# A change to a kernel

A Trainium2 kernel in raw Bass. Each change is traced through the code before it is run; then its result is given, and at the end why.

## The inputs

From the reference program:

~~~python
D_MODEL = 1024
BATCH = 1
SEQ = 256
DEPTH = 2
HEAD_DIM = 64
NA_HEADS = 8
GQA_Q_HEADS = 8
GQA_KV_HEADS = 2
GRID_W = 64
NA_WIN_ROWS = 8
NA_WIN_COLS = 16
SWA_WINDOW = 128
SWA_BLOCK = 128
ROPE_THETA = 10000.0
PEER_HEADS = 8
PEER_N_KEYS = 128
PEER_N_EXPERTS = PEER_N_KEYS * PEER_N_KEYS
PEER_TOPK = 16
PEER_KEY_DIM = 256
PEER_CHUNK = 128
N_BRANCH = 2
EPS = 1e-6
NA_WIDTH = NA_HEADS * HEAD_DIM
GQA_Q_WIDTH = GQA_Q_HEADS * HEAD_DIM
GQA_KV_WIDTH = GQA_KV_HEADS * HEAD_DIM
IN_SPLITS = (NA_WIDTH, 2 * NA_WIDTH, 3 * NA_WIDTH,
             3 * NA_WIDTH + GQA_Q_WIDTH,
             3 * NA_WIDTH + GQA_Q_WIDTH + GQA_KV_WIDTH,
             3 * NA_WIDTH + GQA_Q_WIDTH + 2 * GQA_KV_WIDTH)
IN_COLS = IN_SPLITS[-1] + N_BRANCH * D_MODEL
CTX_LEN = 256
D_MIX = D_MODEL
W_ATTN = D_MIX // 4
W_FOURIER = D_MIX // 4
W_CONV = D_MIX // 4
W_POOL = D_MIX // 4
N_Q_HEADS = W_ATTN // HEAD_DIM
N_KV_HEADS = 2
Q_PER_KV = N_Q_HEADS // N_KV_HEADS
N_FOURIER_HEADS = 4
def setup_inputs(seed=0):
    out = dict(first_inputs(seed))
    for name, value in second_inputs(seed + 1).items():
        if name != "x":
            out[name + "_2"] = value
    return out
def setup_inputs(seed=0):
    import zlib
    import numpy as np
    out = dict(_drawn_inputs(seed))
    spreads = {}
    factors = {'norm_mix': 6.101,
     'gate_bias': 8.0,
     'qk_norm': 7.759,
     'na_rpb': 3.153,
     'swa_sink': 8.0,
     'norm_ffn': 5.435,
     'g_norm1_2': 5.109,
     'g_norm2_2': 10.591,
     'q_norm_g_2': 8.0,
     'k_norm_g_2': 8.0,
     'conv_dw_b_2': 55.588,
     'conv_ln_g_2': 64.0,
     'conv_ln_b_2': 64.0,
     'pool_scale_2': 7.326}
    for name, (base, spread) in spreads.items():
        noise = np.random.default_rng([zlib.crc32(name.encode()), seed]).standard_normal(out[name].shape)
        drawn = base * np.exp(spread * noise) if base else spread * noise
        out[name] = __import__('jax').numpy.asarray(drawn.astype(out[name].dtype))
    for name, factor in factors.items():
        out[name] = (out[name] * factor).astype(out[name].dtype)
    return out
~~~

## The kernel

This version passes the check below. Parts that the changes do not touch are left out, as marked.

~~~python
import math
from contextlib import ExitStack
import numpy as np
import concourse.bass as bass
from concourse import mybir
FP32 = mybir.dt.float32
U32 = mybir.dt.uint32
ALU = mybir.AluOpType
ACT = mybir.ActivationFunctionType
AX = mybir.AxisListType
P = 128
D = 1024
KD = D // P
T = 256
TT = T // P
DEPTH = 2
# ... lines 17 to 29 left out
CONV = 31
CONV_PAD = CONV // 2
# ... lines 32 to 43 left out
MOD_PAD = P // WIDE
# ... lines 45 to 56 left out
C1, C1_N = columns([
    ("ones_d", P), ("head_mean", P), ("rot1", P), ("ident", P), ("iota16", TOPK), ("eps", 1), ("cond", 2 * KD)]
    + [(f"{n}{l}", w) for l in range(DEPTH) for n, w in (
# ... lines 60 to 63 left out
C2, C2_N = columns([(f"{n}{l}", w) for l in range(DEPTH) for n, w in (
    ("g1", KD), ("g2", KD), ("g_q", 1), ("g_k", 1), ("dw_w", 2 * CONV), ("dw_b", 2),
# ... lines 66 to 68 left out
C2_VECTORS = C2["ones_c"][0]
C2_CONTEXT = C2["rot2"][0]
# ... lines 71 to 77 left out
N_BLOCKS = -(-sum(blocks(TILES_MIX1 + TILES_CONTEXT[l]) + blocks(TILES_L2) for l in range(DEPTH)) // RING) * RING
# ... lines 79 to 94 left out
        return False
    return FFO_AT <= beat < FFO_AT + 2 * KD or FFN_AT <= beat < FFO_AT and q % 2 == 1
def last_beside(l, t):
    return max(n for n in range(t * SLOTS, (t + 1) * SLOTS) if beside(l, n))
ON_PE = [[n for n in range(PICKS) if not beside(l, n)] for l in range(DEPTH)]
PLACE = [{n: p for p, n in enumerate(ON_PE[l])} for l in range(DEPTH)]
CONTEXT_FM = (5, 6, 7, 8, 0, 1, 2, 3, 4)
# ... lines 102 to 109 stand in the diff
    beats = {}
    def put(beat, name, n=1):
        beats.setdefault(beat, []).extend([name] * n)
    if l == 0:
        put(2, "cnorm")
        for i in range(N_FM2):
            put(14 + 2 * i, "cfm")
# ... lines 117 to 144 left out
def item_table():
    at, table = 0, {}
    def add(name, n=1):
# ... lines 148 to 150 left out
    def attention(name, units, beside=None):
        for kind, p in attention_order(units // 2):
            if kind in "STO":
                add(name + kind, 2)
            elif beside:
                add(beside)
    for l in range(DEPTH):
        for name, n in (("norm", 1), ("qk", 7), ("headnorm", 7), ("val", 3), ("rot", 3)):
            add(f"{name}{l}", n)
        attention(f"att{l}", N_GATE, f"gate{l}")
        add(f"branch{l}", 8)
        for name, n in (("out", 4), ("fnorm", 1)):
            add(f"{name}{l}", n)
        for name in QUERY_ORDER:
            add(f"{name}{l}")
        context = context_items(l)
        for q in range(CONTEXT_AT[l], GROUPS):
            if q == TILE_GROUPS + Y_AT // GROUP:
                add(f"ytr{l}", 2)
            for name in context.get(q - CONTEXT_AT[l], ()):
                add(name)
        add(f"ytr{l}", 2)
    for l in range(DEPTH):
        for name, n in (("norm2_", 1), ("fm", NORMS_AFTER), ("hn2_", 3), ("fm", N_FM2 - NORMS_AFTER),
                        ("tm", TT), ("rot2_", 2)):
            add(f"{name}{l}", n)
        attention(f"attx{l}", 8)
        for name, n in (("mean", 1), ("dft", 2), ("pool", 2), ("var", 1), ("dft", 1), ("four", 2), ("plin", 2),
                        ("pw", 2), ("out2_", 8), ("fnorm2_", 1),
                        ("ffn", 2 * KF), ("ffo", 8)):
            add(f"{name}{l}", n)
# ... lines 182 to 193 left out
def program(nc, stream, consts1, consts2, x_in, ctx_in, na_bias, experts, out):
    ctx = ExitStack()
    with ctx:
# ... lines 197 to 204 left out
        key_c = sb("key_c", [P, DEPTH, T])
        val_c = sb("val_c", [P, DEPTH, TT, P])
# ... lines 207 to 213 left out
        sc_t = sb("sc_t", [P, KD, MOD_PAD])
        mod_row = sb("mod_row", [P, 2, 512])
        mods = sb("mods", [P, DEPTH, N_MOD, 2])
# ... lines 217 to 279 left out
        def lend(view, at, *shape):
            view = view[:, at:at + math.prod(shape)]
            return view.rearrange("p (a b) -> p a b", b=shape[1]) if len(shape) == 2 else view
        mod_flat = mod_row[:, :, :].rearrange("p a b -> p (a b)")
        c2_c = arena[:, lent_at:lent_at + C2_CONTEXT]
        c2_v = arena[:, spare_at:spare_at + C2_VECTORS]
        h_c = lend(lent, 0, KD, T)
        mix_c = h_c
        raw_c = lend(small, 0, 3, T)
        ca_c = lend(small, 4 * T, 2, T)
        f_c = ca_c
        cv_c = lend(small, 6 * T, 2, T)
        ab_c = lend(small, 0, TT, 2 * T)
        csq_c = lend(small, 0, 2, T)
        cs_c = lend(small, 2 * T, 2, T)
        p_c = lend(mod_flat, 0, TT, 2 * P)
        sq_c = lend(mod_flat, 0, 3, T)
        yf_c = lend(mod_flat, 2 * T, 2, T)
        prob_t_c = [lend(arena, lent_at + C2_CONTEXT, T)]
        assert C2_CONTEXT + T <= HALVES * T
        used[0] = spare_at
        glu_c = carve(2, T + 2 * CONV_PAD)
        zp_c = lend(arena, spare_at, 2, T)
        prob_c = [yf_c[:, 0, :], yf_c[:, 1, :], carve(T)]
        prob_t_c.append(carve(T))
        rs_c = [lend(small, 3 * T, T), prob_c[2], prob_t_c[1]]
        gs1_c = carve(KD)
        gs2_c = carve(KD)
        silu_c = lend(small, 6 * T, 2, T)
        key_raw_c = lend(mod_flat, 0, T)
        key_sq_c = lend(mod_flat, T, T)
        key_rs_c = lend(mod_flat, 2 * T, T)
# ... lines 312 to 321 left out
        glu = carve(2, T + 2 * CONV_PAD)
# ... lines 323 to 330 left out
        ca = carve(2, T)
        cv = carve(2, T)
        prob2 = carve(PROBS, 2 * T)
        assert used[0] <= lent_at
        c2 = arena[:, lent_at:lent_at + C2_N]
        used[0] = lent_at + C2_N
        prob2_t = carve(2, 2 * T)
        yf = carve(2, T)
        cs = carve(2, T)
        hid = carve(KF, T)
        csq = lend(small, 6 * T, 2, T)
        ab = lend(small, 0, TT, 2 * T)
        zp = lend(small, 4 * T, 2, T)
        def k1(name, l=""):
            at, n = C1[f"{name}{l}"]
            return c1[:, at:at + n] if at < C1_FIXED else lent[:, at - C1_FIXED:at - C1_FIXED + n]
        def k2(name, l="", view=c2):
            at, n = C2[f"{name}{l}"]
            return view[:, at:at + n]
        sems = {}
        def sem(name):
            if name not in sems:
                sems[name] = ctx.enter_context(nc.semaphore(name))
            return sems[name]
# ... lines 355 to 364 left out
        class Steps:
            def __init__(self, eng, name):
                self.eng, self.own, self.n = eng, f"{name}_step", {}
            def step(self, ins, name=None, last=True):
                name = name or self.own
                self.n[name] = self.n.get(name, 0) + 1
                ins.then_inc(sem(name), 1)
                if last:
                    self.eng.wait_ge(sem(name), self.n[name])
            def need(self, name, n):
                self.eng.wait_ge(sem(name), n)
            def full(self, name, j=0):
                m = ITEMS[name][j]
                self.eng.wait_ge(bank_full, m + 1)
                return work[m % 4]
            def free(self, ins, name, j=0):
                m = ITEMS[name][j]
                ins.then_inc(bank_free[m % 4], 1)
                self.eng.wait_ge(bank_free[m % 4], m // 4 + 1)
# ... lines 384 to 416 left out
        def _(sp):
# ... lines 418 to 422 left out
                for s in range(RING):
                    sp.wait_ge(block_free[s], i)
                    sp.dma_start(ring[:, s, :, :].rearrange("p a b -> p (a b)"),
                                 stream[bass.ds(i * RING + s, 1), :, :].rearrange("a p n -> p (a n)"))\
                      .then_inc(block_full[s], 16)
            copied(sp, f"ffo{DEPTH - 1}", KD - 1)
            sp.dma_start(out.rearrange("k p t -> p k t"), x1[:, :, :]).then_inc(sem("stored"), 16)
            sp.wait_ge(sem("stored"), 16)
        @block.gpsimd
        def _(pool):
            pool.memset(sc_t[:, :, :], 0.0).then_inc(sem("sc_zero"), 1)
            pool.dma_start(c1[:, :], consts1[:, 0:C1_FIXED]).then_inc(sem("c1_loaded"), 16)
            pool.dma_start(lent[:, :], consts1[:, C1_FIXED:C1_N]).then_inc(sem("lent_loaded"), 16)
            pool.memset(glu_c[:, :, :], 0.0).then_inc(sem("glu_c_zero"), 1)
            for l in range(DEPTH):
                if l:
                    copied(pool, f"ytr{l - 1}", 2 * TT - 1)
                pool.dma_start(bias1[:, :, :].rearrange("p a b -> p (a b)"), na_bias[l, :, :])\
                    .then_inc(sem("bias_loaded"), 16)
                def fetch_up(n):
                    m = l * PICKS + n
                    if m >= ROWS:
                        pool.wait_ge(rows_free[m % ROWS], m // ROWS)
                    pool.indirect_dma_start(up[:, m % ROWS, :], None, experts[2 * l + 1],
                                            bass.IndirectOffsetOnAxis(ap=expert[:, n:n + 1], axis=0))\
                        .then_inc(up_full[m % ROWS], 16)
                for n in range(PICKS):
                    if n % TOPK == 0:
                        pool.wait_ge(sem(f"picked{l}"), n // TOPK + 1)
                    if n == TOPK + ROWS // 2:
                        pool.wait_ge(bank_full, ITEMS[f"score{l}"][PEER_HEADS - 1] + 1)
                        if l == 0:
                            pool.dma_start(xc[:, :, :], ctx_in.rearrange("k p t -> p k t"))\
                                .then_inc(sem("xc_loaded"), 16)
                            pool.dma_start(c2_c, consts2[:, 0:C2_CONTEXT]).then_inc(sem("c2_c_loaded"), 16)
                        else:
                            pool.dma_start(c2_v, consts2[:, 0:C2_VECTORS]).then_inc(sem("c2_v_loaded"), 16)
                    if n == PICKS - ROWS:
                        pool.wait_ge(bank_full, ITEMS["cout" if l == 0 else "cffo"][KD - 1] + 1)
                        if l == 0:
                            pool.dma_start(lent[:, :], consts1[:, C1_FIXED:C1_N]).then_inc(sem("lent_loaded"), 16)
                        else:
                            pool.dma_start(c2, consts2[:, :]).then_inc(sem("c2_loaded"), 16)
                    if n >= ROWS:
                        pool.wait_ge(sem(f"dotted{l}"), (n - ROWS) // GROUP + 1)
                    pool.indirect_dma_start(down[:, (l * PICKS + n) % ROWS, :], None, experts[2 * l],
                                            bass.IndirectOffsetOnAxis(ap=expert[:, n:n + 1], axis=0))\
                        .then_inc(down_full[(l * PICKS + n) % ROWS], 16)
                    if n >= UP_BEHIND:
                        fetch_up(n - UP_BEHIND)
                for n in range(PICKS - UP_BEHIND, PICKS):
# ... lines 474 to 479 stand in the diff
            owed = []
            def mm(o, w, r, start=True, stop=True, inc=None, **kw):
                ins = nc.tensor.matmul(o, w, r, start=start, stop=stop, **kw)
                if inc is not None:
                    ins.then_inc(inc, 1)
                elif owed:
                    ins.then_inc(owed.pop(0), 1)
# ... lines 487 to 532 left out
            def square_sum(name, ready, ones, src, n_k, cols, piece):
                b = bank(name)
                for k in range(n_k):
                    if k % piece == 0:
                        pe.wait_ge(sem(ready), k // piece + 1)
                    mm(b[:, 0:cols], ones, src(k), k == 0, k == n_k - 1,
                       inc=bank_full if k == n_k - 1 else None)
            def transpose_to(o, src, ident, inc=None):
                ins = nc.tensor.transpose(o, src, ident)
# ... lines 542 to 583 left out
            for l in range(DEPTH):
                mod_at = [0]
                def mod_steps(n):
                    for _ in range(n):
# ... lines 588 to 591 left out
                        for c in range(WIDE):
                            mm(acc[c * MOD_PAD:(c + 1) * MOD_PAD, r * 512:(r + 1) * 512], sc_t[:, k, :], tiles(WIDE),
# ... lines 594 to 627 left out
                for j in range(3):
# ... lines 629 to 631 left out
                    src = qk1[:, 8 + 2 * j:10 + 2 * j, :].rearrange("p a b -> p (a b)")
                    mm(b[:, 0:w], k1("rot1"), src[:, 0:w], inc=bank_full)
# ... lines 634 to 713 left out
                def context_mixers():
                    kc = lambda name: k2(name, view=c2_c)
                    for beat in range(94 + 2 * KD):
# ... lines 717 to 759 left out
                                   kt == 0, kt == 1, inc=bank_full if kt else None)
                        elif beat == 61:
                            b = bank("cmean")
                            pe.wait_ge(sem("conv_c"), 2)
                            for k in range(2):
                                mm(b[:, 0:T], kc("ones_c"), cv_c[:, k, :], k == 0, k == 1, inc=bank_full if k else None)
                        elif beat in (64, 67):
                            t = (beat - 64) // 3
                            b = bank("cdft", t)
                            copied(pe, "cfm", N_FM2 - 1)
                            pe.wait_ge(sem("c2_c_loaded"), 16)
                            for a in range(2):
                                mm(b[:, a * T:(a + 1) * T], f_c[:, a, t * P:(t + 1) * P], kc("dft_d"),
                                   inc=bank_full if a else None)
                        elif beat == 73:
                            b = bank("cdft", 2)
                            copied(pe, "cdft", 1)
                            for a in range(2):
                                for t in range(TT):
                                    for part in range(2):
                                        c = (2 * t + part) * T
                                        mm(b[:, a * T:(a + 1) * T],
# ... lines 782 to 849 left out
                for t in range(TT):
# ... lines 851 to 858 left out
                            slot(n)
                        if j % GROUP == GROUP - 1 and n // GROUP >= CONTEXT_AT[l]:
                            next(context, None)
                    if t:
                        for _ in context:
                            pass
                    if l:
                        add_side(t)
                add_up(TT - 1)
                align()
            pe.wait_ge(sem("c2_loaded"), 16)
            for l in range(DEPTH):
                square_sum(f"norm2_{l}", f"sq2_{l}", k1("ones_d"), lambda k: h2[:, k, :], KD, T, 1)
                for i in range(N_FM2):
                    if i == NORMS_AFTER:
                        for j in range(3):
                            b = bank(f"hn2_{l}", j)
                            pe.wait_ge(sem(f"sq_head2_{l}"), j + 1)
                            mm(b[:, 0:T], k1("head_mean"), sq2[:, j, :], inc=bank_full)
                    group(bank(f"fm{l}", i)[:, 0:T], KD, lambda k: h2[:, k, :], True, (f"h2_{l}", 1) if i == 0 else None)
                ws = [tiles(TM_WIDE) for _ in range(KD)]
# ... lines 880 to 885 left out
                read(KD * TM_WIDE)
                for j in range(2):
                    b = bank(f"rot2_{l}", j)
                    pe.wait_ge(sem(f"qk_normed2_{l}"), 2 + j)
                    for a in range(2 - j):
                        mm(b[:, a * T:(a + 1) * T], k2("rot2"), key2[:, T:2 * T] if j else raw2[:, a, :],
                           inc=bank_full if a == 1 - j else None)
                pe.wait_ge(sem(f"keys_c{l}"), 2)
                attention(f"attx{l}", units2(), prob2, prob2_t, (f"rotated2_{l}", 2, f"tm{l}", TT - 1))
                b = bank(f"mean{l}")
                pe.wait_ge(sem(f"conv{l}"), 2)
                for k in range(2):
                    mm(b[:, 0:T], k2("ones_c"), cv[:, k, :], k == 0, k == 1, inc=bank_full if k else None)
                copied(pe, f"fm{l}", N_FM2 - 1)
                for t in range(TT):
                    b = bank(f"dft{l}", t)
                    for a in range(2):
                        mm(b[:, a * T:(a + 1) * T], f2[:, a, t * P:(t + 1) * P], k2("dft_d"),
                           inc=bank_full if a == 1 else None)
                copied(pe, f"tm{l}", TT - 1)
                pm = k2("pool")
# ... lines 907 to 916 left out
                for k in range(2):
                    mm(b[:, 0:T], k2("ones_c"), csq[:, k, :], k == 0, k == 1, inc=bank_full if k else None)
                dn = k2("dft_n")
# ... lines 920 to 964 left out
        def _(act):
            A = Steps(act, "act")
            f = nc.scalar.activation
            def attention(name, units, prob_, prob_t_, beside=None):
                def exps(u):
                    un = units[u]
                    nq, nk, s = len(un["q"]), un["nk"], u % PROBS
                    A.need(f"{name}_score", u + 1)
# ... lines 973 to 985 left out
                for p in range(len(units) // 2):
# ... lines 987 to 990 left out
                        A.free(f(prob_t_[:, u % 2, :], b[:, :], ACT.Copy), f"{name}T", u)
                    gate_of(2 * p + 1)
                    for u in pair:
                        base, nq = units[u]["base"], len(units[u]["q"])
                        b = A.full(f"{name}O", u)
                        A.free(f(units[u]["o"], b[base:base + HD, 0:nq * P], ACT.Copy), f"{name}O", u)
                    for u in pair:
                        if u + 2 * PAIRS_AHEAD < len(units):
                            exps(u + 2 * PAIRS_AHEAD)
            A.need("c1_loaded", 16)
            A.need("sc_zero", 1)
            A.step(f(sc_t[:, :, 0:2], k1("cond").rearrange("p (k s) -> p k s", s=2), ACT.Silu), "cond_silu")
            A.need("x_loaded", 16)
            for l in range(DEPTH):
                def mod_copy(r):
                    A.need(f"mod_full{l}", r + 1)
                    if r >= 2:
                        A.need(f"mod_turned{l}", r - 1)
                    A.step(f(mod_row[:, r % 2, :], acc[:, r * 512:(r + 1) * 512], ACT.Copy), f"mod_row{l}")
                for j in range(KD // 2):
                    if l:
# ... lines 1012 to 1052 left out
                def gates_of(h):
                    c = slice(h * TOPK, (h + 1) * TOPK)
                    A.need(f"logit{l}", h + 1)
                    A.step(f(expd[:, c], expd[:, c], ACT.Exp, accum_out=ssum[:, h:h + 1]), f"expd{l}")
                def weigh(q):
                    A.need(f"dotted{l}", q + 1)
                    A.need(f"gates{l}", q * GROUP // TOPK + 1)
# ... lines 1060 to 1084 left out
                def shift_c(ks, scaled, done, layer, chunk):
                    for k in ks:
                        A.need(scaled, k + 1)
# ... lines 1088 to 1099 left out
                def context_mixers():
                    for beat in range(94):
                        i, odd = divmod(beat - 17, 2)
                        unit, phase = divmod(beat - 38, 3)
                        if beat == 0:
                            A.need("xc_loaded", 16)
# ... lines 1106 to 1110 left out
                        elif 0 <= i < N_FM2 and not odd:
# ... lines 1112 to 1116 left out
                            elif n < 5:
                                A.need("glu_c", 2)
# ... lines 1119 to 1131 left out
                        elif 44 <= beat < 68 and phase == 0:
                            u = unit - 2
                            A.need("score_c", u + 1)
# ... lines 1135 to 1165 left out
                        elif beat in (82, 83):
                            g = beat - 82
                            b = A.full("cplin", g)
                            A.free(f(mix_c[:, 6 + g, :], b[:, 0:T], ACT.Identity,
                                     scale=k2("pool_scale", 0, c2_c)[:, g:g + 1]), "cplin", g)
                        elif beat == 84:
                            root_c(rnorm_f, "cvar")
                        elif beat == 88:
                            for g in range(2):
                                A.need("conv_normed_c", g + 1)
                                A.step(f(cs_c[:, g, :], cv_c[:, g, :], ACT.Silu, scale=k2("ln_g", 0, c2_c)[:, g:g + 1],
                                         bias=k2("ln_b", 0, c2_c)[:, g:g + 1]), "cs_c")
# ... lines 1178 to 1214 left out
                for q in range(GROUPS):
# ... lines 1216 to 1221 left out
                        gates_of(h + 1)
                    if (q + 1) % TILE_GROUPS == 0:
                        if l:
                            A.need(f"summed{l}", (q + 1) // TILE_GROUPS)
                        else:
                            m = l * PICKS + (q + 1) * GROUP - 1
                            act.wait_ge(rows_free[m % ROWS], m // ROWS + 1)
                        for a in range(2):
                            o = slice(a * 512, (a + 1) * 512)
                            A.step(f(y_row[:, o], y_acc[:, o], ACT.Copy), f"y_row{l}")
            A.need("c2_loaded", 16)
            for l in range(DEPTH):
                mod = mods[:, l, :, :]
                for k in range(KD):
                    if l:
                        copied(act, f"ffo{l - 1}", k)
                    else:
                        copied(act, f"ytr{DEPTH - 1}", 2 * (TT - 1) + k // 4)
                    A.step(f(h2[:, k, :], x1[:, k, :], ACT.Square), f"sq2_{l}", last=False)
                b = A.full(f"norm2_{l}")
                A.free(f(rnorm2, b[:, 0:T], ACT.Sqrt, bias=k1("eps")), f"norm2_{l}")
                if l == 0:
                    A.need("qk_normed_c", 4)
                A.step(f(key2[:, 0:T], key_c[:, l, :], ACT.Copy), f"keys_c{l}")
                A.step(f(flat(v2[:, 0:TT, :]), flat(val_c[:, l, :, :]), ACT.Copy), f"keys_c{l}")
                def shift(scaled, done, chunk):
                    for k in range(KD):
                        A.need(scaled, k + 1)
# ... lines 1250 to 1252 left out
                for i, n in enumerate(TOKEN_FM):
# ... lines 1254 to 1264 left out
                    elif n < 7:
                        A.free(f(ca[:, n - 5, :], b[:, 0:T], ACT.Copy), f"fm{l}", i)
                    else:
                        A.free(f(cv[:, n - 7, :], b[:, 0:T], ACT.Sigmoid), f"fm{l}", i)
# ... lines 1269 to 1277 left out
                for g in range(2):
                    A.step(f(csq[:, g, :], cv[:, g, :], ACT.Square), f"csq{l}")
# ... lines 1280 to 1287 left out
                for g in range(2):
                    A.need(f"conv_normed{l}", g + 1)
                    A.step(f(cs[:, g, :], cv[:, g, :], ACT.Silu, scale=k2("ln_g", l)[:, g:g + 1],
                             bias=k2("ln_b", l)[:, g:g + 1]), f"cs{l}")
# ... lines 1292 to 1294 left out
                for g in range(2):
                    b = A.full(f"plin{l}", g)
                    A.free(f(mix[:, 6 + g, :], b[:, 0:T], ACT.Identity, scale=k2("pool_scale", l)[:, g:g + 1]),
# ... lines 1298 to 1313 left out
        def _(dve):
            V = Steps(dve, "dve")
            v = nc.vector
            def stt(o, a, s, b, op0=ALU.mult, op1=ALU.mult):
                return v.scalar_tensor_tensor(o, a, s, b, op0, op1)
            def attention(name, units, prob_, taps=None):
                def score(u):
# ... lines 1321 to 1323 left out
                    if un["bias"] is not None:
                        V.free(stt(prob_[:, s, :], b[:, :], SCALE, un["bias"], ALU.mult, ALU.add), f"{name}S", u)
                    else:
                        V.free(v.tensor_scalar(prob_[:, s, :], b[:, :], SCALE, None, ALU.mult), f"{name}S", u)
                    V.step(v.tensor_reduce(mx[:, s, 0:nq], prob_[:, s, :].rearrange("p (a b) -> p a b", a=nq),
                                           AX.X, ALU.max))
                    if un["sink"] is not None:
                        V.step(v.tensor_scalar(neg_mx[:, s, 0:nq], mx[:, s, 0:nq], un["sink"], -1.0,
                                               ALU.max, ALU.mult), f"{name}_score")
                    else:
                        V.step(v.tensor_scalar(neg_mx[:, s, 0:nq], mx[:, s, 0:nq], -1.0, None, ALU.mult),
                               f"{name}_score")
                def normalise(u):
                    un = units[u]
                    nq, nk, s = len(un["q"]), un["nk"], u % PROBS
                    V.need(f"{name}_exp", sum(len(units[x]["q"]) for x in range(u + 1)))
                    if un["sink"] is not None:
                        V.step(v.tensor_tensor(total[:, s, 0:nq], total[:, s, 0:nq], sink_e[:, s, 0:nq], ALU.add))
                    V.step(v.reciprocal(total[:, s, 0:nq], total[:, s, 0:nq]))
                    for g in range(nq):
                        c = prob_[:, s, g * nk:(g + 1) * nk]
                        ins = v.tensor_scalar(c, c, total[:, s, g:g + 1], None, ALU.mult)
# ... lines 1346 to 1352 left out
                for p in range(len(units) // 2):
# ... lines 1354 to 1359 left out
                    if taps:
                        for _ in range(TAPS_PAIR):
                            next(taps, None)
            V.need("c1_loaded", 16)
            for l in range(DEPTH):
# ... lines 1365 to 1369 left out
                def mod_set(r):
                    n = WIDE * WIDE
                    V.need(f"mod_turned{l}", r + 1)
                    b = acc[:, MOD_ROUNDS * 512:(MOD_ROUNDS + 1) * 512]
                    V.step(v.tensor_tensor(mods[:, l, r * n:(r + 1) * n, :].rearrange("p (c i) s -> p c i s", c=WIDE),
                                           b.rearrange("p (i c z) -> p c i z", i=WIDE, c=WIDE)[:, :, :, 0:2],
                                           k1("b_mod", l)[:, r * n:(r + 1) * n].rearrange("p (c i) -> p c i", c=WIDE)
                                           .unsqueeze(3).broadcast_to([P, WIDE, WIDE, 2]), ALU.add), f"mod_set{l}")
                normalise_features(f"norm{l}", rnorm[:, 0:T], k1("g_mix", l), f"h_mix{l}")
                V.need("bias_loaded", 16 * (l + 1))
                V.need("lent_loaded", 16 * (l + 1))
                for h in range(NA_HEADS):
                    V.step(v.tensor_tensor(bias1[:, h, :], bias1[:, h, :], k1("na_mask"), ALU.add))
# ... lines 1383 to 1390 left out
                for j in range(3):
# ... lines 1392 to 1394 left out
                    V.free(v.tensor_tensor(rtmp[:, 0:w], b[:, 0:w], k1("sin1")[:, 0:w], ALU.mult), f"rot{l}", j)
                    V.step(v.tensor_tensor(q, q, k1("cos1")[:, 0:w], ALU.mult))
                    V.step(v.tensor_tensor(q, q, rtmp[:, 0:w], ALU.add), f"rotated{l}")
                attention(f"att{l}", units1(l), prob)
                mod_set(0)
                for j in range(4):
                    m = flat(merged[:, 2 * j:2 * j + 2, :])
                    b = V.full(f"branch{l}", 2 * j)
                    V.need(f"gated{l}", 4 * (j + 1))
                    V.free(v.tensor_tensor(m, b[:, :], flat(gates[:, 2 * j:2 * j + 2, :]), ALU.mult),
                           f"branch{l}", 2 * j)
                    b = V.full(f"branch{l}", 2 * j + 1)
                    V.free(v.tensor_tensor(mtmp[:, 0, :], b[:, :], flat(gates[:, KD + 2 * j:KD + 2 * j + 2, :]),
                                           ALU.mult), f"branch{l}", 2 * j + 1)
                    V.step(v.tensor_tensor(m, m, mtmp[:, 0, :], ALU.add), f"merged{l}")
                def add_to_residual(item):
                    for j in range(4):
                        b = V.full(item, j)
                        c = flat(x1[:, 2 * j:2 * j + 2, :])
                        V.free(v.tensor_tensor(c, b[:, :], c, ALU.add), item, j)
# ... lines 1415 to 1418 left out
                def top16(values, rest, src, indices):
                    V.step(v.max(values[:, 0:8], src))
                    V.step(v.max_index(indices[:, 0:8], values[:, 0:8], src))
                    V.step(v.match_replace(rest, values[:, 0:8], src, -3.0e38))
                    V.step(v.max(values[:, 8:16], rest))
                    V.step(v.max_index(indices[:, 8:16], values[:, 8:16], rest))
                def rank(n):
# ... lines 1426 to 1432 left out
                    V.step(v.tensor_tensor(cand[:, :, :], sv[:, 0, :].unsqueeze(2).broadcast_to([P, TOPK, TOPK]),
                                           sv[:, 1, :].unsqueeze(1).broadcast_to([P, TOPK, TOPK]), ALU.add))
# ... lines 1435 to 1444 left out
                    V.step(v.tensor_tensor(four, four, si_f[:, :, :].unsqueeze(2).broadcast_to([P, 2, TOPK, TOPK]),
                                           ALU.mult))
                    V.step(v.tensor_reduce(key, eq[:, :, :], AX.X, ALU.add))
                    yield
                    V.step(stt(expert_f, key[:, 0:TOPK], float(KEYS), key[:, TOPK:2 * TOPK], ALU.mult, ALU.add))
# ... lines 1450 to 1452 left out
                def gates_of(n):
                    c = slice(n * TOPK, (n + 1) * TOPK)
                    V.need(f"expd{l}", n + 1)
                    V.step(v.reciprocal(ssum[:, n:n + 1], ssum[:, n:n + 1]))
                    V.step(v.tensor_scalar(gate[:, c], expd[:, c], ssum[:, n:n + 1], None, ALU.mult), f"gates{l}")
                def dots(q):
                    V.need(f"tok{l}", q // TILE_GROUPS + 1)
                    for n in range(q * GROUP, (q + 1) * GROUP):
                        m = l * PICKS + n
                        V.need(f"down_full{m % ROWS}", 16 * (m // ROWS + 1))
                        row = down[:, m % ROWS, :]
                        ins = v.scalar_tensor_tensor(row, row, 1.0, tok, ALU.mult,
                                                     ALU.mult, accum_out=dot[:, n:n + 1])
                    V.step(ins, f"dotted{l}")
                def add_beside(n):
                    t, j = divmod(n, SLOTS)
                    m = l * PICKS + n
                    V.need(f"weighed{l}", n + 1)
                    V.need(f"up_full{m % ROWS}", 16 * (m // ROWS + 1))
                    if not any(beside(l, m) for m in range(t * SLOTS, n)):
                        if t:
                            V.full(f"ytr{l}", 2 * t - 1)
                        ins = v.tensor_scalar(y_side, up[:, m % ROWS, :], gel[:, n:n + 1], None, ALU.mult)
                    else:
                        ins = stt(y_side, up[:, m % ROWS, :], gel[:, n:n + 1], y_side, ALU.mult, ALU.add)
                    ins.then_inc(rows_free[m % ROWS], 1)
                    V.need(f"rows_free{m % ROWS}", m // ROWS + 1)
# ... lines 1480 to 1483 left out
                def add_up(t):
                    for a in range(2):
                        b = V.full(f"ytr{l}", 2 * t + a)
                        o = x1[:, 4 * a:4 * a + 4, t * P:(t + 1) * P]
                        V.free(v.tensor_tensor(o, b[:, :].rearrange("p (a b) -> p a b", b=P), o, ALU.add),
                               f"ytr{l}", 2 * t + a)
                def scales_c(gs, g, layer, chunk, view):
                    V.step(stt(gs.unsqueeze(2), mods[:, layer, chunk * KD:(chunk + 1) * KD, 0:1], 1.0,
                               k2(g, layer, view).unsqueeze(2), ALU.add, ALU.mult))
# ... lines 1493 to 1498 left out
                def add_gated_c(item, n, chunk):
                    b = V.full(item, n)
                    V.free(stt(xc[:, n, :], b[:, 0:T], mods[:, 0, chunk * KD + n, 0:1], xc[:, n, :], ALU.mult, ALU.add),
                           item, n)
                def convolve_c():
                    for n in range(2):
                        w = k2("dw_w", 0, c2_c)[:, n * CONV:(n + 1) * CONV]
                        o = cv_c[:, n, :]
                        for j in range(CONV):
                            src = glu_c[:, n, j:j + T]
                            if j == 0:
                                V.step(v.tensor_scalar(o, src, w[:, 0:1], k2("dw_b", 0, c2_c)[:, n:n + 1],
                                                       ALU.mult, ALU.add))
                            else:
                                V.step(stt(o, src, w[:, j:j + 1], o, ALU.mult, ALU.add),
                                       "conv_c" if j == CONV - 1 else None)
                            yield
                def context_mixers():
                    taps = convolve_c()
                    for beat in range(98 + 2 * KD):
                        unit, phase = divmod(beat - 38, 3)
                        if beat == 6:
                            V.need("c2_c_loaded", 16)
                            scales_c(gs1_c, "g1", 0, 1, c2_c)
                            scales_c(gs2_c, "g2", 0, 4, c2_c)
                        elif beat == 7:
                            inverse_c(rnorm_f, "cnorm")
                        elif 8 <= beat < 12:
                            normalise_c(range(2 * beat - 16, 2 * beat - 14), gs1_c, "hs_c")
                        elif beat in (23, 25):
                            n = (beat - 23) // 2
                            V.need("glu_c_zero", 1)
                            copied(dve, "cfm", 2 + n)
                            V.step(v.tensor_tensor(glu_c[:, n, CONV_PAD:CONV_PAD + T], ca_c[:, n, :], cv_c[:, n, :],
                                                   ALU.mult), "glu_c")
                        elif beat in (32, 34, 36):
                            j = (beat - 32) // 2
                            inverse_c(rs_c[j], "chn", j)
                            o = key_c[:, 0, :] if j == 2 else raw_c[:, j, :]
                            V.step(stt(o, raw_c[:, j, :], k2("g_k" if j == 2 else "g_q", 0, c2_c), rs_c[j]),
                                   "qk_normed_c")
                        elif 42 <= beat < 66 and phase == 1:
# ... lines 1541 to 1545 left out
                            V.free(v.tensor_scalar(prob_c[s], b[:, 0:T], SCALE, None, ALU.mult), "cS", u)
                            V.step(v.tensor_reduce(mx[:, s, 0:1], prob_c[s], AX.X, ALU.max))
                            V.step(v.tensor_scalar(neg_mx[:, s, 0:1], mx[:, s, 0:1], -1.0, None, ALU.mult), "score_c")
                        elif 46 <= beat < 70 and phase == 2:
                            u = unit - 2
                            s = u % 3
                            V.need("exp_c", u + 1)
                            V.step(v.reciprocal(total[:, s, 0:1], total[:, s, 0:1]))
                            V.step(v.tensor_scalar(prob_c[s], prob_c[s], total[:, s, 0:1], None, ALU.mult),
# ... lines 1555 to 1559 left out
                        elif beat == 86:
                            inverse_c(rnorm_f, "cvar")
                            for n in range(2):
                                V.step(v.tensor_tensor(cv_c[:, n, :], cv_c[:, n, :], rnorm_f, ALU.mult), "conv_normed_c")
                        elif beat >= 98 and beat % 2 == 0:
                            add_gated_c("cout", (beat - 98) // 2, 2)
                        if 26 <= beat < 26 + CONV:
# ... lines 1567 to 1569 left out
                def context_rest():
                    for beat in range(124):
                        j, turn = divmod(beat - FFN_AT - 5, 3)
                        if beat == 7:
                            inverse_c(rnorm_f, "cfnorm")
                        elif 8 <= beat < 12:
                            normalise_c(range(2 * beat - 16, 2 * beat - 14), gs2_c, "hsf_c")
                        elif 0 <= j < KF and turn == 0:
                            copied(dve, "cffn", 2 * j)
                            b = V.full("cffn", 2 * j + 1)
                            V.free(v.tensor_tensor(hid_c(j), silu_c[:, j % 2, :], b[:, 0:T], ALU.mult), "cffn", 2 * j + 1)
                        elif FFO_AT + 5 <= beat < FFO_AT + 5 + 2 * KD and (beat - FFO_AT) % 2:
                            add_gated_c("cffo", (beat - FFO_AT - 5) // 2, 5)
                        elif beat == 110:
                            V.need("c2_v_loaded", 16)
                            scales_c(gs1_c, "g1", 1, 1, c2_v)
                        elif beat == 112:
                            inverse_c(rnorm_f, "cknorm")
                        elif beat in (113, 114):
                            normalise_c(range(4 * beat - 452, 4 * beat - 448), gs1_c, "hsk_c")
                        elif beat == 123:
                            inverse_c(key_rs_c, "ckn")
                            V.step(stt(key_c[:, 1, :], key_raw_c, k2("g_k", 1, c2_v), key_rs_c), "qk_normed_c")
                        yield
                context = context_rest() if l else context_mixers()
                for n in range(2):
                    for _ in rank(n):
                        pass
                for q in range(GROUPS):
# ... lines 1599 to 1604 left out
                    dots(q)
                    next(ranking, None)
                    if q % TILE_GROUPS:
                        add_group(q - 1)
                    if q % TILE_GROUPS == Y_AT and q > Y_AT:
                        add_up(q // TILE_GROUPS - 1)
                    if q >= CONTEXT_AT[l]:
                        next(context, None)
                add_group(GROUPS - 1)
                add_up(TT - 1)
            V.need("c2_loaded", 16)
            for l in range(DEPTH):
                mod = mods[:, l, :, :]
                for gs, g, chunk in ((gs1, "g1", 1), (gs2, "g2", 4)):
                    V.step(stt(gs.unsqueeze(2), mod[:, chunk * KD:(chunk + 1) * KD, 1:2], 1.0, k2(g, l).unsqueeze(2),
                               ALU.add, ALU.mult))
                def normalise_tokens(item, gs, done):
                    copied(dve, item, 0)
                    V.step(v.reciprocal(rnorm2, rnorm2))
                    for k in range(KD):
                        V.step(stt(h2[:, k, :], x1[:, k, :], gs[:, k:k + 1], rnorm2), done, last=False)
                normalise_tokens(f"norm2_{l}", gs1, f"hs2_{l}")
# ... lines 1627 to 1635 stand in the diff
                            src = glu[:, n, j:j + T]
                            if j == 0:
                                V.step(v.tensor_scalar(o, src, w[:, 0:1], k2("dw_b", l)[:, n:n + 1],
                                                       ALU.mult, ALU.add))
                            else:
                                V.step(stt(o, src, w[:, j:j + 1], o, ALU.mult, ALU.add),
                                       f"conv{l}" if j == CONV - 1 else None)
                            yield
                taps = convolve()
                for _ in range(TAPS_FIRST):
                    next(taps)
                for j in range(3):
# ... lines 1648 to 1650 left out
                    V.step(stt(o, o, k2("g_k" if j == 2 else "g_q", l), rs2[:, j, :]), f"qk_normed2_{l}")
                for _ in range(TAPS_NEXT):
                    next(taps)
                for j in range(2):
# ... lines 1655 to 1658 left out
                    V.free(v.tensor_tensor(wide(rtmp2), wide(b), wide(k2("sin2")), ALU.mult), f"rot2_{l}", j)
                    V.step(v.tensor_tensor(q, q, wide(k2("cos2")), ALU.mult))
                    V.step(v.tensor_tensor(q, q, wide(rtmp2), ALU.add), f"rotated2_{l}")
                attention(f"attx{l}", units2(), prob2, taps)
                b = V.full(f"mean{l}")
                V.step(v.tensor_tensor(cv[:, 0, :], cv[:, 0, :], b[:, 0:T], ALU.subtract))
                V.free(v.tensor_tensor(cv[:, 1, :], cv[:, 1, :], b[:, 0:T], ALU.subtract), f"mean{l}")
                copied(dve, f"var{l}", 0)
                V.step(v.reciprocal(rnorm2, rnorm2))
                for n in range(2):
                    V.step(v.tensor_tensor(cv[:, n, :], cv[:, n, :], rnorm2, ALU.mult), f"conv_normed{l}")
                def add_gated(item, chunk):
                    for n in range(KD):
                        b = V.full(item, n)
                        o = x1[:, n, :]
                        V.free(stt(o, b[:, 0:T], mod[:, chunk * KD + n, 1:2], o, ALU.mult, ALU.add), item, n)
                add_gated(f"out2_{l}", 2)
                normalise_tokens(f"fnorm2_{l}", gs2, f"hsf2_{l}")
                for j in range(KF):
                    copied(dve, f"ffn{l}", 2 * j)
                    b = V.full(f"ffn{l}", 2 * j + 1)
                    V.free(v.tensor_tensor(hid[:, j, :], silu_a[:, j % 2, :], b[:, 0:T], ALU.mult),
# ... lines 1681 to 1689 left out
def stream_parts(a):
# ... lines 1691 to 1721 left out
    for l in range(DEPTH):
# ... lines 1723 to 1756 left out
    for l in range(DEPTH):
# ... lines 1758 to 1785 left out
def first_constants(a):
# ... lines 1787 to 1811 left out
    for l in range(DEPTH):
# ... lines 1813 to 1820 left out
def second_constants(a):
# ... lines 1822 to 1851 left out
    for l in range(DEPTH):
# ... lines 1853 to 1856 left out
        v[f"dw_w{l}"] = a["conv_dw_w_2"][l].T.reshape(2, P, CONV).transpose(1, 0, 2).reshape(P, 2 * CONV)
        v[f"dw_b{l}"] = per_partition(a["conv_dw_b_2"][l])
# ... lines 1859 to 1862 left out
def bias_array(rpb):
# ... lines 1864 to 1867 left out
    full = rpb[:, :, dr, dc].reshape(DEPTH, NA_HEADS, TT, P, T)
    return full.transpose(0, 3, 1, 2, 4).reshape(DEPTH, P, NA_HEADS * TT * T)
def kernel(**inputs):
# ... lines 1871 to 1873 left out
    arrays = {
        "stream": stream_array(a),
        "consts1": first_constants(a),
        "consts2": second_constants(a),
# ... lines 1878 to 1880 left out
        **{f"experts_{n}{l}": a[f"peer_{n}"][l] for l in range(DEPTH) for n in ("down", "up")},
# ... lines 1882 to 1889 left out
~~~

## The check

Each version is built for the chip and then run in the instruction-level simulator with its race detector on. The run must end, and the outputs must be finite and agree with the reference within bounds. A version can fail by a data race, a semaphore race, a deadlock, NaN or inf, wrong values, a read of memory that it has not written, or a refusal by the build. The simulator fills memory that was never written with NaN and refuses most reads of bytes that still belong to an earlier tile.

## Change 1, to the kernel above

~~~diff
--- before.py
+++ after.py
@@ -102,8 +102,8 @@
 CONTEXT_UNITS = 8
 TOKEN_FM = (5, 6, 7, 8, 0, 1, 2, 3, 4)
 NORMS_AFTER = 8
-TAPS_FIRST, TAPS_NEXT = 28, 12
-TAPS_PAIR = -(-(2 * CONV - TAPS_FIRST - TAPS_NEXT) // 4)
+TAPS_FIRST, TAPS_NEXT = 14, 7
+TAPS_PAIR = -(-(CONV - TAPS_FIRST - TAPS_NEXT) // 4)
 PAIRS_AHEAD = 2
 PROBS = 2 * (PAIRS_AHEAD + 1)
 def context_items(l):
@@ -474,6 +474,19 @@
                     fetch_up(n)
             copied(pool, f"ytr{DEPTH - 1}", 2 * TT - 1)
             pool.memset(glu[:, :, :], 0.0).then_inc(sem("glu_zero"), 1)
+            G = Steps(pool, "pool")
+            G.need("c2_loaded", 16)
+            for l in range(DEPTH):
+                w = k2("dw_w", l)[:, CONV:2 * CONV]
+                o = cv[:, 1, :]
+                G.need("glu_made", l + 1)
+                for j in range(CONV):
+                    src = glu[:, 1, j:j + T]
+                    if j == 0:
+                        G.step(nc.gpsimd.tensor_scalar(o, src, w[:, 0:1], k2("dw_b", l)[:, 1:2], ALU.mult, ALU.add))
+                    else:
+                        G.step(nc.gpsimd.scalar_tensor_tensor(o, src, w[:, j:j + 1], o, ALU.mult, ALU.add),
+                               f"conv{l}" if j == CONV - 1 else None)
         @block.tensor
         def _(pe):
             at = [0]
@@ -1627,9 +1640,10 @@
                 V.need("glu_zero", 1)
                 for n in range(2):
                     copied(dve, f"fm{l}", TOKEN_FM.index(7 + n))
-                    V.step(v.tensor_tensor(glu[:, n, CONV_PAD:CONV_PAD + T], ca[:, n, :], cv[:, n, :], ALU.mult))
+                    V.step(v.tensor_tensor(glu[:, n, CONV_PAD:CONV_PAD + T], ca[:, n, :], cv[:, n, :], ALU.mult),
+                           "glu_made" if n else None)
                 def convolve():
-                    for n in range(2):
+                    for n in range(1):
                         w = k2("dw_w", l)[:, n * CONV:(n + 1) * CONV]
                         o = cv[:, n, :]
                         for j in range(CONV):
~~~

### Trace

1. The hunks, in the diff's order.
 - Constants: `TAPS_FIRST, TAPS_NEXT` go from 28, 12 to 14, 7, and `TAPS_PAIR` is computed from `CONV` instead of `2 * CONV`.
 - Pool: after the `glu` memset, a `Steps(pool, "pool")` waits on `c2_loaded`. For each layer it waits on `glu_made`, then runs 31 taps over `glu[:, 1, :]` into `cv[:, 1, :]`. Semaphores touched are `pool_step` (new), `glu_made` (new) and `conv{l}`.
 - Vector, product: the `n == 1` product now increments `glu_made`; the `n == 0` product still increments `dve_step`.
 - Vector, `convolve`: `for n in range(1)`, so only `cv[:, 0, :]` is produced there.

2. Tap counts. `CONV` is 31, and 14 + 7 = 21 leaves 10. `-(-10 // 4)` is 3. `units2()` feeds items added by `attention(f"attx{l}", 8)`, so there are 4 pairs. Taps done after the pairs are 24, 27, 30, then 31 in the fourth, where `next(taps, None)` absorbs the end of the generator. The bare `next(taps)` calls stop at 21, so none raises StopIteration. All 31 Vector taps are emitted before `V.full(f"mean{l}")`. This closes.

3. Can the Pool read `glu` or the weights too early? The weights come from `k2("dw_w", l)`, in `c2`, and `G.need("c2_loaded", 16)` waits for the full DMA count. The centre of `glu[:, 1, :]` is written by Vector in the step that increments `glu_made`. The pads come from the Pool's own memset. That memset increments `glu_zero`, Vector executes `V.need("glu_zero", 1)` before the product, and the Pool waits for `glu_made`. The pads are therefore ordered through Vector, which also meets the Trainium skill's warning in the GPSIMD page that Pool program order alone does not order its cores. Closed by `G.need("glu_made", l + 1)`: count 1 for layer 0, 2 for layer 1, one increment per layer.

4. Does the Pool's first write of `cv[:, 1, :]` overlap earlier users? Scalar writes it as the sigmoid gate, Vector waits with `copied(dve, f"fm{l}", TOKEN_FM.index(7 + n))` and reads it in the product. The Pool's tap 0 comes after `glu_made`, which fires on completion of that read. This closes for both the write and the read.

5. Chained taps on the Pool. Taps 0 to 29 use `name=None`, so each increments `pool_step` and waits for its own count: 30 after layer 0's tap 29, 31 at layer 1's tap 0. Only the Pool increments `pool_step`. Each tap sees the previous result of `o`. Shapes are `[P, T]` with `[P, 1]` scalars, all in SBUF, so the rule that GpSimd cannot touch PSUM is met. Whether `scalar_tensor_tensor` is accepted on this engine the Trainium skill does not say; the printed lines neither refuse nor confirm it.

6. Reuse across layers. At layer 1 Vector overwrites `glu[:, 1, :]`. Is layer 0's Pool read over? Vector first passed `V.full("mean0")`, whose matmuls follow `pe.wait_ge(sem("conv0"), 2)`. If that count contains both engines' last taps, the Pool has finished. Two increments exist in total, one per engine, so the value 2 requires both. The mean matmuls and the subtracts of `cv` are ordered by the same wait.

7. The waits inside `step` on `conv{l}`. The helper keeps `self.n` per `Steps` object, then does `ins.then_inc(sem(name), 1)` and `self.eng.wait_ge(sem(name), self.n[name])`. Before the change, one object `V` issued both last taps: counts 1 and 2, both its own. Now `V` issues one with `self.n["conv0"]` = 1, and `G` issues one with its own `self.n["conv0"]` = 1. Both engines increment the one semaphore `conv0`, and both wait for it to reach 1.

8. Is there an order between those two increments? After `glu_made`, the Pool runs 31 taps guarded only by `pool_step`. Vector runs 21 taps around the head norms and rotation, then 10 during attention, guarded by `dve_step` and attention semaphores. No line makes Vector's tap 30 wait for the Pool's, or the reverse; the first common point is PE's wait for 2. So either increment can arrive first.
 - Pool first: `conv0` is 1, and Vector's later `wait_ge(conv0, 1)` passes before its own tap 30 has completed.
 - Vector first: the Pool's wait for 1 passes before the Pool's own tap 30 has completed.
 
 Whichever engine comes second has a wait that the other engine's increment meets. The same holds for `conv1`.

9. Does this spoil data? After its tap 30, Vector next reads `cv[:, 0, :]` behind `V.full(f"mean{l}")`, itself behind `conv0` at 2. The Pool next waits for `glu_made` at 2, also past that point. So the premature pass seems to let no byte be read early, and no data race or wrong value follows. The ambiguity lies in the semaphore itself: a wait for 1 whose satisfying increment is not determined.

10. Could some other printed semaphore show this pattern is tolerated? `bank_free` is incremented by several engines, but `free` waits for `m // 4 + 1`, and reuse of bank `m % 4` by a later item needs the earlier release, if PE's bank helper (left out) waits as its name suggests. `rows_free` likewise counts one release per refetch of a slot, with `pool.wait_ge(rows_free[m % ROWS], m // ROWS)` before the next fetch. Those increments are serialised, so they give no cover to `conv{l}`, whose two increments are concurrent.

11. Deadlock. The Pool needs `ytr` copied, `c2_loaded` and `glu_made`; Vector's product needs `glu_zero`, issued before any Pool wait on `glu_made`. PE needs both last taps and neither waits for PE's mean. No cycle appears.

12. Weighing. Buffers, taps and layer reuse close. The fault is the shared `conv{l}`, with a private count of 1 in `V` and in `G`, unordered on every schedule and first met in layer 0 of the second stage. Acceptance of the Pool's `scalar_tensor_tensor` is a smaller open risk at build. The forecast is a semaphore race on `conv0`.

Verdict before the run: it fails with a semaphore race (chance of passing: 17 in 100).

### Result

The version was refused by the build.

~~~text
ValueError: I-4227: Engine Pool is invalid for TensorScalarPtr instruction. Must be DVE. A scalar_tensor_tensor runs only on the Vector engine (DVE), and the compiler refuses the program. Use nc.vector.scalar_tensor_tensor
  line 1901, in kernel: program(nc, *args[:6], args[6:], out)
  line 431, in program: @block.gpsimd
  line 488, in _: G.step(nc.gpsimd.scalar_tensor_tensor(o, src, w[:, j:j + 1], o, ALU.mult, ALU.add),
~~~

## Trying a fix

Error I-4227 refuses `nc.gpsimd.scalar_tensor_tensor` on Pool, at line 488 inside `program`: the instruction must run on DVE. Change 1 added that call for taps 1 to 30; step 5 left its acceptance open. The repair keeps those taps on Pool as a `tensor_scalar` product and a `tensor_tensor` sum. They need a scratch, `hid[:, 0, :]`, first used for its own purpose in `ffn{l}`. Steps 7 and 8 found a second slip: `V` and `G` each wait for `conv{l}` at 1. With `last=False` only PE's wait for 2 remains. The change's `pool_step` and `glu_made` also draw on a limited store of semaphores. Pool steps can continue `glu_zero`, and the product `glu_c`, whose two earlier increments make Pool's counts 3 and 4.

~~~diff
--- before.py
+++ after.py
@@ -474,11 +474,12 @@
                     fetch_up(n)
             copied(pool, f"ytr{DEPTH - 1}", 2 * TT - 1)
-            pool.memset(glu[:, :, :], 0.0).then_inc(sem("glu_zero"), 1)
             G = Steps(pool, "pool")
+            G.own = "glu_zero"
+            G.step(pool.memset(glu[:, :, :], 0.0))
             G.need("c2_loaded", 16)
             for l in range(DEPTH):
                 w = k2("dw_w", l)[:, CONV:2 * CONV]
                 o = cv[:, 1, :]
-                G.need("glu_made", l + 1)
+                G.need("glu_c", l + 3)
                 for j in range(CONV):
                     src = glu[:, 1, j:j + T]
@@ -486,6 +487,7 @@
                         G.step(nc.gpsimd.tensor_scalar(o, src, w[:, 0:1], k2("dw_b", l)[:, 1:2], ALU.mult, ALU.add))
                     else:
-                        G.step(nc.gpsimd.scalar_tensor_tensor(o, src, w[:, j:j + 1], o, ALU.mult, ALU.add),
-                               f"conv{l}" if j == CONV - 1 else None)
+                        G.step(nc.gpsimd.tensor_scalar(hid[:, 0, :], src, w[:, j:j + 1], None, ALU.mult))
+                        G.step(nc.gpsimd.tensor_tensor(o, o, hid[:, 0, :], ALU.add),
+                               f"conv{l}" if j == CONV - 1 else None, last=j < CONV - 1)
         @block.tensor
         def _(pe):
@@ -1642,5 +1644,5 @@
                     copied(dve, f"fm{l}", TOKEN_FM.index(7 + n))
                     V.step(v.tensor_tensor(glu[:, n, CONV_PAD:CONV_PAD + T], ca[:, n, :], cv[:, n, :], ALU.mult),
-                           "glu_made" if n else None)
+                           "glu_c" if n else None)
                 def convolve():
                     for n in range(1):
@@ -1654,5 +1656,5 @@
                             else:
                                 V.step(stt(o, src, w[:, j:j + 1], o, ALU.mult, ALU.add),
-                                       f"conv{l}" if j == CONV - 1 else None)
+                                       f"conv{l}" if j == CONV - 1 else None, last=j < CONV - 1)
                             yield
                 taps = convolve()
~~~

The refused call is gone and the patched version has no semaphore name beyond the kernel's own. Pool alone increments `glu_zero`, each step after the last, so Vector's wait for 1 stays safe. Scalar's wait for `glu_c` at 2 lies in the first stage, before counts 3 and 4. PE's wait for 2 orders both final sums. Remaining risks are a left-out use of `hid`'s bytes or of `glu_c`, and a restriction on the Pool forms; all look small. Chance of passing: 82 in 100.

The patched version passed the check.

The run confirms that the build accepts both Pool forms and that the program passes the check; the patched version was not run on a chip. The patch cures the fault and keeps the split over two engines, but gives up the fused taps and each engine's own wait on its final tap. No run tested the `last=False` hunks or the reuse of `glu_zero` and `glu_c` alone, so their need is unproven. For the two waits on the shared `conv{l}`, a separate semaphore for the Pool's last tap, with its own wait on PE, is another form; it does nothing for the refused instruction.

## Why change 1 failed

The deciding rule is the builder's: "A scalar_tensor_tensor runs only on the Vector engine (DVE)". It is applied while the program is constructed, before any semaphore is exercised. Before the change, the taps of both channel blocks were issued through `nc.vector`, which protected them from it.

The shared `conv{l}` falls under another rule, which no run tested: for these two increments of 1, the one that a wait for 1 did not count is safe only when it is ordered after the wait or after the one that the wait counted.

On a chip. The build refuses this version, so no program exists and nothing reaches a chip.

The trace in hindsight. Step 5 stopped short. It reached the deciding line and left the acceptance of `scalar_tensor_tensor` on the Pool open. Step 12 went wrong in the weighing: it called that question "a smaller open risk at build" and forecast a semaphore race, although a refused build comes before any run.

The printed code gave a warning. The old kernel's fused operations go through `v.scalar_tensor_tensor` with `v = nc.vector`, while its printed Pool block holds memsets, DMAs and waits. That is a hint and no prohibition, so legality needed the builder's rule.

Steps 7 and 8 hold as a reading of the code: `V` and `G` each wait for 1 on the shared `conv{l}`, and nothing orders the two increments. No run shows it as a race. The patched version has neither wait on the last tap and leaves PE's wait for 2.

To carry over. When work moves from the Vector engine to the Pool, check each instruction's engine legality before any ordering question: here `scalar_tensor_tensor` is Vector-only, while `tensor_scalar` and `tensor_tensor` were accepted on the Pool.
